# A change to a kernel

A Trainium2 kernel in Tile. Each change is traced through the code before it is run; then its result is given, and at the end why.

## The inputs

From the reference program:

~~~python
D_MODEL = 1024
BATCH = 1
SEQ = 256
DEPTH = 2
GRID_W = 64
CTX_LEN = 256
HEAD_DIM = 64
EPS = 1e-6
MASK_VALUE = -1e30
ROPE_THETA = 10000.0
N_MOD = 9
D_FF = 256 * ((8 * D_MODEL // 3 + 255) // 256)
HG_WIDTH = D_MODEL // 4
HG_DK = 64
HG_HEADS = HG_WIDTH // HG_DK
HG_DV = HG_WIDTH // HG_HEADS
HG_CHUNK = 64
NA_WIDTH = 3 * D_MODEL // 8
NA_HEADS = NA_WIDTH // HEAD_DIM
NA_ROWS = 8
NA_COLS = 16
SW_WIDTH = D_MODEL - HG_WIDTH - NA_WIDTH
SW_HEADS = SW_WIDTH // HEAD_DIM
SW_KV_HEADS = 2
SW_KV_WIDTH = SW_KV_HEADS * HEAD_DIM
SW_WINDOW = 128
SW_BLOCK = 128
MIX_WIDTH = HG_WIDTH + NA_WIDTH + SW_WIDTH
IN_SPLITS = (HG_WIDTH,) * 5 + (NA_WIDTH,) * 3 + (SW_WIDTH, SW_KV_WIDTH, SW_KV_WIDTH)
IN_WIDTH = sum(IN_SPLITS)
kernel_name = 'hybrid_hgrn2_natten_swa_prefix_dit'
_drawn_inputs = setup_inputs
def setup_inputs(seed: int = 0) -> dict:
    key = jax.random.key(seed)
    ks = jax.random.split(key, 17)
    f32 = jnp.float32
    def nrm(k, shape, scale):
        return jax.random.normal(k, shape, f32) * scale
    return {
        'x': nrm(ks[0], (BATCH, SEQ, D_MODEL), 1.0),
        'c': nrm(ks[1], (BATCH, D_MODEL), 1.0),
        'ctx': nrm(ks[2], (BATCH, CTX_LEN, D_MODEL), 1.0),
        'c_ctx': nrm(ks[3], (D_MODEL,), 1.0),
        'ada_w': nrm(ks[4], (DEPTH, D_MODEL, N_MOD * D_MODEL), 0.5 * D_MODEL ** -0.5),
        'ada_b': nrm(ks[5], (DEPTH, N_MOD * D_MODEL), 0.02),
        'norm_g': 1.0 + nrm(ks[6], (DEPTH, 3, D_MODEL), 0.02),
        'ffn_w1': nrm(ks[7], (DEPTH, 2, D_MODEL, D_FF), D_MODEL ** -0.5),
        'ffn_w3': nrm(ks[8], (DEPTH, 2, D_MODEL, D_FF), D_MODEL ** -0.5),
        'ffn_w2': nrm(ks[9], (DEPTH, 2, D_FF, D_MODEL), D_FF ** -0.5),
        'w_in': nrm(ks[10], (DEPTH, D_MODEL, IN_WIDTH), D_MODEL ** -0.5),
        'w_out': nrm(ks[11], (DEPTH, MIX_WIDTH, D_MODEL), MIX_WIDTH ** -0.5),
        'hg_lb_logits': nrm(ks[12], (DEPTH, 2, HG_WIDTH), 0.5),
        'hg_norm_g': 1.0 + nrm(ks[13], (DEPTH, HG_WIDTH), 0.02),
        'na_rpb': nrm(ks[14], (DEPTH, NA_HEADS, 2 * NA_ROWS - 1, 2 * NA_COLS - 1), 0.1),
        'sw_sink': nrm(ks[15], (DEPTH, SW_HEADS), 0.5),
        'final_g': 1.0 + nrm(ks[16], (D_MODEL,), 0.02),
    }
def setup_inputs(seed=0):
    import zlib
    import numpy as np
    out = dict(_drawn_inputs(seed))
    spreads = {}
    factors = {'norm_g': 7.618,
     'hg_lb_logits': 8.0,
     'hg_norm_g': 8.0,
     'na_rpb': 32.047,
     'sw_sink': 8.0,
     'final_g': 8.425}
    for name, (base, spread) in spreads.items():
        noise = np.random.default_rng([zlib.crc32(name.encode()), seed]).standard_normal(out[name].shape)
        drawn = base * np.exp(spread * noise) if base else spread * noise
        out[name] = jnp.asarray(drawn.astype(out[name].dtype))
    for name, factor in factors.items():
        out[name] = (out[name] * factor).astype(out[name].dtype)
    return out
~~~

## The kernel

This version passes the check below. Parts that the changes do not touch are left out, as marked.

~~~python
import numpy as np
import concourse.bacc as bacc
import concourse.bass as bass
import concourse.tile as tile
from concourse import mybir
from concourse.bass_utils import run_bass_kernel_spmd
F32 = mybir.dt.float32
F32R = mybir.dt.float32r
AF = mybir.ActivationFunctionType
OP = mybir.AluOpType
AX = mybir.AxisListType
D = 1024
KC = D // 128
DFF = 2816
NF = DFF // 128
DEPTH = 2
SEQ = 256
TOK = 512
INW = 3072
EPS = 1e-6
NEG = -1e30
C_ID, C_COL, C_SW, C_COS, C_SIN, C_ROT, C_HG, C_B2 = 0, 128, 384, 1152, 1408, 1664, 1792, 2240
C_SEL = 2242
C_END = 2244
HGQ, HGZF, HGZB, HGI, HGG = 0, 256, 512, 768, 1024
NAQ, NAK, NAV, SWQ, SWK, SWV = 1280, 1664, 2048, 2432, 2816, 2944
def constants():
    c = np.zeros((128, C_END), np.float32)
    c[:, C_ID:C_ID + 128] = np.eye(128)
    p = np.arange(128)
# ... lines 31 to 40 stand in the diff
    ang = (pos[:, :, None] * inv).astype(np.float32)
    e = p % 64
    c[:, C_COS:C_COS + 256] = np.cos(ang)[:, e // 32, e % 16].T
    c[:, C_SIN:C_SIN + 256] = np.sin(ang)[:, e // 32, e % 16].T
    for m in range(128):
        if m % 32 < 16:
            c[m + 16, C_ROT + m] = -1.0
        else:
            c[m - 16, C_ROT + m] = 1.0
    s = (p % 64)[:, None]
    tt = np.arange(64)[None, :]
    for i in range(6):
        m = 1 << i
        c[:, C_HG + 64 * i:C_HG + 64 * (i + 1)] = (s // (2 * m) == tt // (2 * m)) & (s // m != tt // m)
    c[:, C_HG + 384:C_HG + 448] = s == tt
# ... lines 56 to 60 left out
class Stream:
    def __init__(self, K, ahead_raw=1, ahead_unit=5):
        self.K = K
        self.reqs = []
        self.units = []
# ... lines 66 to 68 left out
        self.raw = {}
# ... lines 70 to 72 left out
        self.late = 0
    def add(self, shape, dmas, views):
        r = len(self.reqs)
        self.reqs.append((shape, dmas, len(views)))
        for v in views:
            self.units.append((r, v))
    def _dma(self, upto):
        K = self.K
        while self.done_dma <= min(upto, len(self.reqs) - 1):
            shape, dmas, _ = self.reqs[self.done_dma]
            t = K.raw.tile([128] + list(shape), F32, tag="raw", name="raw")
            for dst, src in dmas:
                K.nc.sync.dma_start(dst(t), src)
            self.raw[self.done_dma] = t
            self.done_dma += 1
    def convert(self):
        K = self.K
# ... lines 90 to 94 left out
        hi = K.slot(shp, F32R, "whi")
        lo = K.slot(shp, F32R, "wlo")
        for ins in (K.nc.scalar.activation(hi, v, AF.Copy),
                    K.nc.vector.tensor_tensor(out=lo, in0=v, in1=hi.bitcast(F32), op=OP.subtract)):
# ... lines 99 to 114 left out
    live = [[g, max(tot, 1e-6), 0.0] for g, tot in streams]
# ... lines 116 to 122 left out
    live = [[g, max(tot, 1e-6), 0.0] for g, tot in streams]
# ... lines 124 to 135 left out
def chain(*gens):
    for g in gens:
        yield from g
def drain(g):
    for _ in g:
# ... lines 141 to 151 left out
def prio_gen(tc, d, g):
    while True:
# ... lines 154 to 158 left out
        yield c
EARLIER = -450
class Kern:
    def __init__(self, tc, ins, out):
        self.tc = tc
        self.nc = tc.nc
        self.ins = ins
        self.out = out
    def slot(self, shape, dt, name):
        return self.slots.tile(shape, dt, tag="slot", name=name)
    def half(self, name, shape=(128, 512), dt=F32):
        return self.halves.tile(list(shape), dt, tag="half", name=name)
    def small(self, name, n=8):
        return self.smalls.tile([128, n], F32, tag="small", name=name)
    def mm(self, name="mm"):
        return self.psm.tile([128, 512], F32, tag="mm", name=name)
    def aux(self, name="aux"):
        return self.psa.tile([128, 512], F32, tag="aux", name=name)
    def split(self, hi, lo, src):
        self.nc.scalar.activation(hi, src, AF.Copy)
        self.nc.vector.tensor_tensor(out=lo, in0=src, in1=hi.bitcast(F32), op=OP.subtract)
    pinned = False
    def mmul(self, *args, **kw):
# ... lines 182 to 192 stand in the diff
        I = self.ins
        def cols(src, l, j, rows0, nk, width, c0, n=256):
            base = src[l, j] if j is not None else src[l]
            off = base.offset + rows0 * 128 * width + c0
            return bass.AP(tensor=base.tensor, offset=off, ap=[[width, 128], [128 * width, nk], [1, n]])
        two = [lambda t: t[:, :, 0:128], lambda t: t[:, :, 128:256]]
        def pair(src, l, j, rows0, nk, width, c0):
            st.add((nk, 256), [(lambda t: t, cols(src, l, j, rows0, nk, width, c0))], two)
# ... lines 201 to 207 left out
        def win(l):
# ... lines 209 to 211 left out
            st.add((KC, 256), [(lambda t: t, cols(w, l, None, 0, KC, INW, HGI))],
                   [lambda t: t[:, 0:4, :], lambda t: t[:, 4:8, :]])
            for k0 in (0, 4):
                st.add((4, 512), [(lambda t: t[:, :, 0:384], cols(w, l, None, k0, 4, INW, NAV, 384)),
                                  (lambda t: t[:, :, 384:512], cols(w, l, None, k0, 4, INW, SWV, 128))],
                       [lambda t: t[:, 0:2, :], lambda t: t[:, 2:4, :]])
            for j in range(3):
                st.add((KC, 256), [(lambda t: t[:, :, 0:128], cols(w, l, None, 0, KC, INW, NAQ + 128 * j, 128)),
                                   (lambda t: t[:, :, 128:256], cols(w, l, None, 0, KC, INW, NAK + 128 * j, 128))],
                       two)
            st.add((KC, 256), [(lambda t: t[:, :, 0:128], cols(w, l, None, 0, KC, INW, SWK, 128)),
                               (lambda t: t[:, :, 128:256], cols(w, l, None, 0, KC, INW, SWQ, 128))], two)
            pair(w, l, None, 0, KC, INW, SWQ + 128)
        def wout(l):
            for dp in range(0, KC, 2):
                pair(I["w_out"], l, None, 0, 5, D, dp * 128)
            for dp in range(0, KC, 2):
                st.add((3, 256), [(lambda t: t, cols(I["w_out"], l, None, 5, 3, D, dp * 128))], [lambda t: t])
# ... lines 230 to 234 left out
    def ada_load(self, l, blk, q):
        src = self.ins["ada_w"]
        r = self.slot([128, 2, 512], F32, "adaraw")
# ... lines 238 to 241 left out
    def ada_put(self, l, m, bs, src):
# ... lines 243 to 245 left out
        dst = self.mod[l][:, m, 4 * bs[0]:4 * bs[0] + 4 * nb, :].rearrange("p (b c) t -> p c b t", b=nb)
# ... lines 247 to 257 left out
        ps = self.aux("adaps")
# ... lines 259 to 269 left out
    def ada_gen(self, l, ms):
        nc = self.nc
        parts = [(l, 2 * m + b, q) for m in ms for b in range(2) for q in range(4)]
        raws = {}
# ... lines 274 to 278 left out
        for mi, m in enumerate(ms):
# ... lines 280 to 305 left out
            nc.scalar.activation(ev, ps, AF.Copy)
            yield 4
            p2 = self.aux("adap2")
            for cb in range(4):
                nc.tensor.transpose(p2[:, cb * 128:cb * 128 + 128], ev[:, cb * 128:cb * 128 + 128], self.ident)
            self.ada_put(l, m, [0, 1], p2.rearrange("p (c b t x) -> p c b t x", b=2, t=2, x=32)[:, :, :, :, 0])
            self.ada_done.add((l, m))
            yield 1
    ada_credit = 0
    ada_then = None
    def side(self, *jobs):
        for l, ms in jobs:
            yield from self.load_bias(l) if ms is None else self.ada_gen(l, ms)
    def tick(self, n=None):
        self.ada_credit = min(self.ada_credit, 0) + (ADA_RATE[self.ph] if n is None else n)
        while self.ada_credit > 0 and self.ada_it is not None:
# ... lines 322 to 328 left out
    def rstd(self, ps, n, scale):
        nc = self.nc
        w = self.small("rs", 32)
        r0, v, r, t = (w[:, i * 8:i * 8 + n] for i in range(4))
        nc.scalar.activation(r0, ps, AF.Sqrt, bias=self.eps[:, 0:1], scale=scale)
        nc.vector.tensor_scalar(v, ps, scale, EPS, op0=OP.mult, op1=OP.add)
        nc.vector.reciprocal(r, r0)
        nc.vector.tensor_tensor(out=t, in0=r, in1=r, op=OP.mult)
        nc.vector.tensor_tensor(out=t, in0=t, in1=v, op=OP.mult)
        nc.vector.tensor_scalar(t, t, -0.5, 1.5, op0=OP.mult, op1=OP.add)
        nc.vector.tensor_tensor(out=r, in0=r, in1=t, op=OP.mult)
        return r
    def token_rstd(self, ssq):
        ps = self.aux("ssqps")
        for i in range(2):
            self.nc.tensor.matmul(ps[:, i:i + 1], ssq[:, i * 128:i * 128 + 128], self.ones[:, 0:1],
                                  start=True, stop=True)
        return self.rstd(ps[:, 0:2], 2, 1.0 / D)
    def update(self, l, m, d, ps, segs):
        for s in segs:
            sl = slice(s * SEQ, s * SEQ + SEQ)
            self.nc.vector.scalar_tensor_tensor(self.x[:, d, sl], ps[:, sl], self.mod[l][:, m, d, s:s + 1],
# ... lines 351 to 360 stand in the diff
                             k == 0, k == KC - 1)
            for k in range(4):
                prod(k, 0, 1)
            scale = norm.block(3)
            prod(0, 2, 3)
            self.ada_columns(0, 3, scale)
            prod(1, 2, 3)
            prod(2, 2, 3)
# ... lines 369 to 377 left out
            self.pinned = False
# ... lines 379 to 382 left out
        ps = [self.mm() for _ in us]
        for k, i in order:
            u, h = us[i], norm.hp[k]
            self.mm3(ps[i][:, 0:SEQ + 2], u[0][:, k], u[1][:, k], h[:, 0], h[:, 1], k == 0, k == KC - 1)
# ... lines 387 to 390 left out
        vs = [self.st.take() for _ in range(4)] if more is not None else None
        with Prio(self.tc, -100):
            for i in range(4):
                t = self.half("first")
                self.nc.vector.tensor_tensor(out=t[:, 0:SEQ + 1], in0=ps[i][:, 0:SEQ + 1],
                                             in1=norm.bc[0][:, 0:SEQ + 1], op=OP.mult)
                take(i, 0, t[:, 0:SEQ], t[:, SEQ:SEQ + 1])
        norm.upto(0, 3)
        if len(segs) > 1:
            sl = slice(SEQ, TOK)
            ps = [self.mm() for _ in us]
            for k, i in order:
                u, h = us[i], norm.h[k]
                self.mm3(ps[i][:, sl], u[0][:, k], u[1][:, k], h[:, 0, sl], h[:, 1, sl], k == 0, k == KC - 1)
# ... lines 405 to 413 left out
        for _ in range(4):
# ... lines 415 to 418 left out
    def ffn(self, l, j, norm, nxt):
# ... lines 420 to 425 left out
        for gi, (f0, f1) in enumerate(GROUPS):
            gs = []
            for fp in range(f0, f1, 2):
# ... lines 429 to 452 left out
                else:
                    ps = [self.mm() for _ in range(4)]
                    for b in range(4):
                        hi, lo = st.take()
# ... lines 457 to 471 left out
            last = gi == len(GROUPS) - 1
# ... lines 473 to 511 left out
    def proj(self, h, n):
        hi, lo = self.st.take()
        ps = self.mm()
# ... lines 515 to 518 left out
    def proj_hg(self, l, norm, R):
        nc = self.nc
        nq = TOK if l < DEPTH - 1 else SEQ
        R.nq = nq
        R.QK = [self.slot([128, 2, 512], F32, "qk") for _ in range(2)]
        R.gate = self.slot([128, 2, 512], F32, "gate")
        def take(i, s, t, b):
            dst = R.QK[i][:, 0] if i < 2 else R.gate[:, i - 2]
            nc.scalar.activation(dst[:, s * SEQ:s * SEQ + SEQ], t, AF.Silu, bias=0.0 if b is None else b)
        R.F = [self.slot([128, 2, 512], F32, "f") for _ in range(2)]
        R.K2 = [self.slot([128, 2, 512], F32, "k2") for _ in range(2)]
        R.Q2 = [self.slot([128, 2, 512], F32, "q2") for _ in range(2)]
        def gates(i, ps):
            dr, p = i // 2, i % 2
            lb = self.lb[:, l, dr, p:p + 1]
            ilb = self.ilb[:, l, dr, p:p + 1]
            nc.scalar.activation(R.F[p][:, dr], ps, AF.Sigmoid)
            nc.scalar.activation(R.K2[p][:, dr], ps, AF.Sigmoid, scale=-1.0)
            nc.vector.tensor_scalar(R.F[p][:, dr], R.F[p][:, dr], ilb, lb, op0=OP.mult, op1=OP.add)
            nc.vector.tensor_scalar(R.K2[p][:, dr], R.K2[p][:, dr], ilb, None, op0=OP.mult)
        alone = nq == SEQ
        self.first(norm, [self.st.take() for _ in range(4)], range(nq // SEQ), take, gates if alone else None)
        h = norm.h
        self.st.au = 3
        if not alone:
            for i in range(4):
                gates(i, self.proj(h, TOK))
        R.vi = self.slot([128, 4, 256], F32, "vi")
        us = [self.st.take() for _ in range(2)]
        for tt in range(4):
            ps = self.mm()
            for k in range(KC):
                self.mm3(ps[:, 0:256], h[k][:, 0, tt * 128:tt * 128 + 128], h[k][:, 1, tt * 128:tt * 128 + 128],
                         us[k // 4][0][:, k % 4], us[k // 4][1][:, k % 4], k == 0, k == KC - 1)
            nc.scalar.activation(R.vi[:, tt], ps[:, 0:256], AF.Copy)
            self.st.pump()
    def proj_v_na(self, l, h, R):
        nc = self.nc
        nq = R.nq
        R.V = [self.slot([128, 2, 512], F32, "v") for _ in range(2)]
        pss = [self.mm() for _ in range(4)]
        for kk in range(4):
            hi, lo = self.st.take()
            for i in range(2):
                k = 2 * kk + i
                for tt in range(4):
                    self.mm3(pss[tt], h[k][:, 0, tt * 128:tt * 128 + 128], h[k][:, 1, tt * 128:tt * 128 + 128],
                             hi[:, i], lo[:, i], k == 0, k == KC - 1)
                    yield 0.65
            self.st.pump()
        for tt in range(4):
            if tt % 2 == 0:
                nc.scalar.activation(R.V[tt // 2][:, tt % 2], pss[tt], AF.Copy)
            else:
                nc.vector.tensor_copy(R.V[tt // 2][:, tt % 2], pss[tt])
        for j in range(3):
            for u in range(2):
                n = nq if u == 0 else TOK
# ... lines 577 to 587 stand in the diff
                    R.kl["na"] += kl
    def stack_q(self, src, n, scale):
        nc = self.nc
        s = self.slot([128, 2, 512], F32R, "qs")
        for hh in range(2):
            own, oth = slice(hh * 64, hh * 64 + 64), slice(64 - hh * 64, 128 - hh * 64)
            nc.scalar.activation(s[own, hh, 0:n], src[own, 0:n], AF.Copy, scale=scale)
            nc.vector.scalar_tensor_tensor(s[oth, hh, 0:n], src[own, 0:n], scale, s[own, hh, 0:n].bitcast(F32),
                                           op0=OP.mult, op1=OP.subtract)
        return [s[:, 0], s[:, 1]]
    def stack_k(self, src):
        nc = self.nc
        s = self.slot([128, 2, 512], F32R, "ks")
        kl = self.slot([128, 2, 512], F32R, "kls")
        for hh in range(2):
            own, oth = slice(hh * 64, hh * 64 + 64), slice(64 - hh * 64, 128 - hh * 64)
            nc.scalar.activation(s[own, hh], src[own], AF.Copy)
            nc.scalar.activation(s[oth, hh], src[own], AF.Copy)
            for dst in (own, oth):
                nc.vector.tensor_tensor(out=kl[dst, hh], in0=src[own], in1=s[own, hh].bitcast(F32), op=OP.subtract)
        return [s[:, 0], s[:, 1]], [kl[:, 0], kl[:, 1]]
    def proj_sw(self, l, h, R):
        nc = self.nc
        nq = R.nq
        after = None
        for j in range(4):
            n = TOK if j == 0 else nq
# ... lines 615 to 627 stand in the diff
                    ks, kl = self.stack_k(dst)
                    R.k["sw"] = [ks[0]] * 3 + [ks[1]] * 3
                    R.kl["sw"] = [kl[0]] * 3 + [kl[1]] * 3
                else:
                    R.q["sw"] += self.stack_q(dst, n, 1.0)
        after()
        yield 0.5
    def rope(self, lat):
        nc = self.nc
        rot = self.aux("rot")
        nc.tensor.matmul(rot[:, 0:SEQ], self.rotm, lat, start=True, stop=True)
        t = self.half("rope")
        nc.vector.tensor_tensor(out=t[:, 0:SEQ], in0=lat, in1=self.cos, op=OP.mult)
        nc.vector.tensor_tensor(out=t[:, SEQ:TOK], in0=rot[:, 0:SEQ], in1=self.sin, op=OP.mult)
        nc.vector.tensor_tensor(out=lat, in0=t[:, 0:SEQ], in1=t[:, SEQ:TOK], op=OP.add)
    def hgrn(self, l, R, p):
        nc = self.nc
        nq = R.nq
        ntq = nq // 128
        QK, F, K2, Q2 = R.QK[p], R.F[p], R.K2[p], R.Q2[p]
        nc.gpsimd.tensor_tensor(out=QK[:, 1, 0:nq], in0=K2[:, 0, 0:nq], in1=K2[:, 1, 0:nq], op=OP.add)
        nc.vector.tensor_tensor(out=Q2[:, 0, 0:nq], in0=QK[:, 0, 0:nq], in1=F[:, 1, 0:nq], op=OP.mult)
        nc.vector.tensor_tensor(out=Q2[:, 1, 0:nq], in0=QK[:, 0, 0:nq], in1=F[:, 0, 0:nq], op=OP.mult)
        T = self.slot([128, 2, 512], F32, "tot")
        at = self.half("at", (128, 2, 4, 64))
        tot = F
# ... lines 654 to 659 left out
        def level(li, kop, qop):
            msk = self.hgm[:, li * 64:li * 64 + 64][:, None, :].to_broadcast([128, ntq, 64])
            lvs = [self.aux("lv")[:, 0:256].rearrange("p (t c) -> p t c", t=4) for _ in range(2)]
            for c in range(nq // 64):
# ... lines 664 to 666 left out
            for hh in range(2):
                if li == 6:
                    nc.vector.tensor_tensor(out=at[:, hh, 0:ntq], in0=lvs[hh][:, 0:ntq], in1=msk, op=OP.mult)
                else:
                    nc.vector.copy_predicated(at[:, hh, 0:ntq], msk.bitcast(mybir.dt.uint32), lvs[hh][:, 0:ntq])
# ... lines 672 to 674 left out
        for li in range(6):
            m = 1 << li
            kl = self.half("klev")
            v = K2[:, 0, 0:nq]
            nc.scalar.activation(kl[:, 0:nq].rearrange("p (b h m) -> p b h m", h=2, m=m),
                                 bass.AP(tensor=v.tensor, offset=v.offset,
                                         ap=[list(v.ap[0]), [2 * m, nq // (2 * m)], [512 + m, 2], [1, m]]), AF.Copy)
            level(li, lambda hh, c: kl[hh * 64:hh * 64 + 64, c * 64:c * 64 + 64],
                  lambda hh, c: pick(Q2, hh, c, m))
            yield 2.0
            nb = TOK // (2 * m)
            tv = tot[:, :, toff:toff + TOK // m].rearrange("p d (b h) -> p d b h", h=2)
            def upd(eng, arr, row, side, dr, n):
                b = n // (2 * m)
                a = arr[:, row, 0:n].rearrange("p (b h m) -> p b h m", h=2, m=m)[:, :, side, :]
                eng.tensor_tensor(out=a, in0=a, op=OP.mult,
                                  in1=tv[:, dr, 0:b, 1 - side:2 - side].to_broadcast([128, b, m]))
            upd(nc.vector, Q2, 1, 1, 0, nq)
            upd(nc.gpsimd, K2, 0, 0, 0, TOK)
            upd(nc.vector, Q2, 0, 0, 1, nq)
            upd(nc.gpsimd, K2, 1, 1, 1, TOK)
            nc.vector.tensor_tensor(out=T[:, :, out_off:out_off + nb], in0=tv[:, :, :, 0], in1=tv[:, :, :, 1],
                                    op=OP.mult)
            tot, toff = T, out_off
            out_off += nb
            yield 2.0
        tot64 = T[:, :, toff:toff + 8]
        kT = [self.half("kT", (128, 4, 128)) for _ in range(2)]
        for dr in range(2):
            ps = self.aux("kTps")
            for tt in range(4):
                nc.tensor.transpose(ps[:, tt * 128:tt * 128 + 128], K2[:, dr, tt * 128:tt * 128 + 128], self.ident)
            nc.scalar.activation(kT[dr].rearrange("p t c -> p (t c)"), ps, AF.Copy)
        yield 3.0
        St = self.slot([128, 2, 8, 64], F32, "state")
        for dr in range(2):
            U = [self.aux("U")[:, 0:256].rearrange("p (t c) -> p t c", t=4) for _ in range(2)]
            order = [4, 5, 6, 7, 0, 1, 2, 3] if dr == 0 else [7, 6, 5, 4, 3, 2, 1, 0]
            for c in order[:-1]:
                par, tt = c % 2, c // 2
                rows = slice(par * 64, par * 64 + 64)
                for hh in range(2):
                    nc.tensor.matmul(U[par][hh * 64:hh * 64 + 64, tt],
                                     kT[dr][rows, tt, hh * 64:hh * 64 + 64],
                                     R.vi[rows, tt, p * 128 + hh * 64:p * 128 + hh * 64 + 64],
                                     start=True, stop=True)
            for i in range(7):
                c, nx = order[i], order[i + 1]
                if i == 0:
                    nc.vector.tensor_copy(St[:, dr, nx], U[c % 2][:, c // 2])
                else:
# ... lines 726 to 755 stand in the diff
        for i in range(ntq):
            nc.tensor.matmul(ms[:, 2 * i:2 * i + 2], sqt[:, i * 128:i * 128 + 128], self.blk2,
                             start=True, stop=True)
        r = self.rstd(ms[:, 0:2 * ntq], 2 * ntq, 1.0 / 64)
        yield 3.0
        bc = self.aux("hgbc")
        for i in range(ntq):
            for hh in range(2):
                nc.tensor.matmul(bc[hh * 64:hh * 64 + 64, i * 128:i * 128 + 128],
                                 r[:, 2 * i + hh:2 * i + hh + 1].to_broadcast([128, 64]), self.ident,
                                 start=True, stop=True)
        nc.vector.tensor_tensor(out=og[:, 0:nq], in0=og[:, 0:nq], in1=bc[:, 0:nq], op=OP.mult)
        o = self.slot([128, 2, 512], F32R, "o")
        self.split(o[:, 0, 0:nq], o[:, 1, 0:nq], og[:, 0:nq])
        R.o[p] = o
        yield 3.0
    def attention(self, l, R, kind):
        nc = self.nc
        nqt = R.nq // 128
# ... lines 775 to 782 stand in the diff
            k0, nk = (0, TOK) if qt < 2 else (SEQ, SEQ)
# ... lines 784 to 793 stand in the diff
                    b = h * 2 + qt
# ... lines 795 to 815 stand in the diff
            U[i, hh] = P
        def stage_t(i, hh):
            nk = TOK if units[i][1] < 2 else SEQ
# ... lines 819 to 846 stand in the diff
                R.o[(2 if kind == "na" else 5) + j] = o
        n = len(units)
        for i in range(n + 2):
            while not ready(i):
                yield None
            for hh in range(2):
# ... lines 853 to 864 stand in the diff
            yield None
        self.st.au = 5
        self.need(l, 5)
        for d in range(KC):
            hi, lo = self.st.take()
# ... lines 870 to 876 stand in the diff
    def w_out_end(self, l, R, nxt):
        n = R.nq
        def prod(ps, u, sl):
            for i in range(3):
                o = R.o[5 + i]
                self.mm3(ps[:, sl], u[0][:, i], u[1][:, i], o[:, 0, sl], o[:, 1, sl], i == 0, i == 2)
        nxt.ready()
        self.st.au = 9
        self.st.late = 100
        units = []
        for dp in range(KC // 2):
            u = self.st.take()
            for i in range(2):
                d, v = 2 * dp + i, tuple(t[:, :, 128 * i:128 * i + 128] for t in u)
                if nxt.nseg == 2 and dp >= 2:
                    units.append((d, v))
                    continue
                ps = self.mm()
                prod(ps, v, slice(0, n))
# ... lines 896 to 899 left out
        if units:
            self.tail(units, prod, l, 5, nxt)
        self.st.au = 6
        self.st.late = 0
    def mixer(self, l, norm, nxt):
        class R:
            pass
        R.o = [None] * 8
# ... lines 908 to 913 stand in the diff
            for g in (a, b) * 100:
                c = next(g, None)
                if c is not None:
                    yield c
        def att():
            for kind in ("na", "sw"):
                yield from prio_gen(self.tc, EARLIER, self.attention(l, R, kind))
        weave((chain(self.proj_v_na(l, norm.h, R), self.proj_sw(l, norm.h, R), self.w_out(l, R)), 99.0),
              (hg(), 170.0), (att(), 30.0))
        self.w_out_end(l, R, nxt)
    def load_bias(self, l):
        nc = self.nc
        src = self.ins["na_rpb"]
        n = 6 * 15 * 31
        scr = self.dram.tile([64, n], F32, tag="scr", name="scr")
        self.tc.keep_in_program_order(
            nc.sync.dma_start(scr, bass.AP(tensor=src.tensor, offset=src[l].offset, ap=[[0, 64], [1, n]])))
        yield 4
        for h in range(6):
            for qt in range(2):
                for r in range(2):
                    off = scr.offset + h * 465 + (7 - (2 * qt + r)) * 31 + 15
                    dst = self.bias[r * 64:r * 64 + 64, 2 * h + qt, :].rearrange("p (a b) -> p a b", a=4)
                    nc.sync.dma_start(dst, bass.AP(tensor=scr.tensor, offset=off,
                                                   ap=[[n - 1, 64], [31, 4], [1, 64]]))
                    yield 0.5
# ... lines 940 to 947 stand in the diff
        with tc.tile_pool(name="cst", bufs=1) as cst, \
                tc.tile_pool(name="slots", bufs=28) as self.slots, \
                tc.tile_pool(name="raws", bufs=3) as self.raw, \
                tc.tile_pool(name="halves", bufs=12) as self.halves, \
                tc.tile_pool(name="smalls", bufs=12) as self.smalls, \
                tc.tile_pool(name="ssqs", bufs=2) as self.ssqs, \
                tc.tile_pool(name="dram", bufs=1, space=bass.MemoryType.DRAM) as self.dram, \
                tc.tile_pool(name="psm", bufs=4, space=bass.MemoryType.PSUM) as self.psm, \
                tc.tile_pool(name="psa", bufs=4, space=bass.MemoryType.PSUM) as self.psa:
            self.body(cst)
    def body(self, cst):
        nc = self.nc
        I = self.ins
        self.plan()
        rows = self.slot([128, 384], F32, "rows")
        nc.sync.dma_start(rows[0:84, 0:128], I["vecs"][0:84])
# ... lines 964 to 966 left out
        xraw = []
        for nm in ("x", "ctx"):
            for i in range(2):
                t = self.slot([128, D], F32, "xraw")
                nc.sync.dma_start(t, I[nm][i * 128:i * 128 + 128, :])
                xraw.append(t)
        nc.sync.dma_start(rows[0:72, 128:256], I["vecs"][84:156])
        nc.sync.dma_start(rows[0:72, 256:384], I["vecs"][156:228])
        raws = {(blk, q): self.ada_load(0, blk, q) for blk in (2, 0) for q in range(4)}
        self.st._dma(1)
        raws.update({(blk, q): self.ada_load(0, blk, q) for blk in (3, 1) for q in range(4)})
        self.ident = cc[:, C_ID:C_ID + 128]
        self.colmask = cc[:, C_COL:C_COL + 256]
        self.swb = cc[:, C_SW:C_SW + 768].rearrange("p (a b) -> p a b", a=3)
# ... lines 981 to 992 left out
        self.bias = cst.tile([128, 13, 256], F32, name="bias")
        nc.vector.memset(self.bias[:, 12, :], 0.0)
        self.x = cst.tile([128, KC, TOK], F32, name="xT")
# ... lines 996 to 998 left out
        ps = self.aux("vecps")
        nc.tensor.transpose(ps[:, 0:84], rows[0:84, 0:128], self.ident[0:84, 0:84])
        nc.vector.tensor_copy(vec[:, 0:84], ps[:, 0:84])
        ps = self.aux("vecps")
        nc.tensor.transpose(ps[:, 0:72], rows[0:72, 128:256], self.ident[0:72, 0:72])
        nc.tensor.transpose(ps[:, 72:144], rows[0:72, 256:384], self.ident[0:72, 0:72])
# ... lines 1005 to 1007 left out
        self.hgn = vec[:, 72:76]
        logit = vec[:, 76:84].rearrange("p (l q) -> p l q", l=2)
        self.adab = vec[:, 84:228]
        self.s32 = cst.tile([128, KC, 32], F32, name="s32")
        nc.vector.memset(self.s32, 0.0)
        self.s2 = self.s32[:, :, 0:2]
        nc.scalar.activation(self.s2.rearrange("p k t -> p t k"), vec[:, 0:16].rearrange("p (t k) -> p t k", t=2),
                             AF.Silu)
        norm = Norm(self, 0, 0, 2)
        ss = self.small("ss")
# ... lines 1018 to 1029 stand in the diff
            norm.spread(sg)
        self.ada_done = {(0, 0), (0, 1)}
        nc.sync.dma_start(cc[:, 128:C_B2], I["consts"][:, 128:C_B2])
# ... lines 1033 to 1052 stand in the diff
                    norm.modulate(sg, (d, d + 1))
        norm.block = block
        norm.boot2 = boot2
        def bounds():
            lbw = cst.tile([128, 6, 4], F32, name="lbw")
            mx, e0, e1, sm, p0, p1 = (lbw[:, i] for i in range(6))
            nc.vector.tensor_tensor(out=mx, in0=logit[:, 0], in1=logit[:, 1], op=OP.max)
            for i, e in enumerate((e0, e1)):
                nc.vector.tensor_tensor(out=e, in0=logit[:, i], in1=mx, op=OP.subtract)
            nc.scalar.activation(lbw[:, 1:3], lbw[:, 1:3], AF.Exp)
            nc.vector.tensor_tensor(out=sm, in0=e0, in1=e1, op=OP.add)
            nc.vector.reciprocal(sm, sm)
            nc.vector.tensor_tensor(out=p0, in0=e0, in1=sm, op=OP.mult)
            nc.vector.tensor_tensor(out=p1, in0=e1, in1=sm, op=OP.mult)
# ... lines 1067 to 1069 left out
            nc.vector.tensor_tensor(out=lbf[:, 0], in0=p0, in1=p0, op=OP.subtract)
            nc.vector.tensor_tensor(out=lbf[:, 1], in0=p0, in1=p1, op=OP.add)
            nc.vector.tensor_tensor(out=lbf[:, 1], in0=lbf[:, 1], in1=p0, op=OP.subtract)
            nc.vector.tensor_scalar(self.ilb, self.lb, -1.0, 1.0, op0=OP.mult, op1=OP.add)
# ... lines 1074 to 1076 left out
        for l in range(DEPTH):
            last = l == DEPTH - 1
            nxt = Norm(self, l, 1, 2)
            self.ffn(l, 0, norm, nxt)
            norm, nxt = nxt, Norm(self, l, 2, 1 if last else 2)
            self.mixer(l, norm, nxt)
            if not last:
                self.ada_then = self.side((1, [0, 1]), (1, None), (1, [2, 3, 4, 5, 6, 7, 8]))
            norm, nxt = nxt, (Final(self) if last else Norm(self, l + 1, 0, 2))
# ... lines 1086 to 1088 left out
class Norm:
# ... lines 1090 to 1101 left out
    def sq(self, d, s):
        K = self.K
# ... lines 1104 to 1114 left out
    def pre(self, d):
        K = self.K
# ... lines 1117 to 1126 left out
        two = shift.to_broadcast([128, 2])
# ... lines 1128 to 1145 left out
    def spread(self, s):
        K = self.K
        self.bc[s] = K.half("rbc")
        K.nc.gpsimd.memset(self.bc[s][:, SEQ:SEQ + 1], 1.0)
        ps = K.aux("rbc")
# ... lines 1151 to 1154 left out
    def modulate(self, s, ds):
        K = self.K
# ... lines 1157 to 1174 left out
class Final(Norm):
    def __init__(self, K):
        super().__init__(K, None, None, 1)
        self.ps = None
# ... lines 1179 to 1182 left out
    def partial(self, d):
        K = self.K
# ... lines 1185 to 1194 left out
    def finish(self):
        K = self.K
# ... lines 1197 to 1199 left out
        ps = K.psm.tile([128, 512], F32, tag="mm", name="ssqps")
# ... lines 1201 to 1212 left out
GROUPS = ((0, 8), (8, 16), (16, 22))
ADA_RATE = {(0, 0): 4.4, (0, 1): 4.0, (1, 0): 3.2, (1, 1): 3.2}
def kernel(x, c, ctx, c_ctx, ada_w, ada_b, norm_g, ffn_w1, ffn_w3, ffn_w2, w_in, w_out,
           hg_lb_logits, hg_norm_g, na_rpb, sw_sink, final_g):
    def rows(a):
# ... lines 1218 to 1235 left out
    ins = {k: nc.dram_tensor(f"in_{k}_dram", list(v.shape), mybir.dt.from_np(v.dtype), kind="ExternalInput").ap()
# ... lines 1237 to 1242 left out
~~~

## The check

Each version is built for the chip and then run in the instruction-level simulator with its race detector on. The run must end, and the outputs must be finite and agree with the reference within bounds. A version can fail by a data race, a semaphore race, a deadlock, NaN or inf, wrong values, a read of memory that it has not written, or a refusal by the build. The simulator fills memory that was never written with NaN and refuses most reads of bytes that still belong to an earlier tile. Tile gives a tile its slot at its first write; tiles of one tag take their slots in the order in which the code first writes them, while other ready work may be reordered; a deadlock over slots is found when the kernel is built.

## Change 1, to the kernel above

~~~diff
--- before.py
+++ after.py
@@ -31,10 +31,10 @@
     col = np.arange(64)
     c0 = np.clip(col - 8, 0, 48)
     ok = (col[None, :] >= c0[:, None]) & (col[None, :] < c0[:, None] + 16)
-    c[:, C_COL:C_COL + 256] = np.where(ok[p % 64][:, np.arange(256) % 64], 0.0, NEG)
+    c[:, C_COL:C_COL + 256] = np.where(ok[p % 64][:, np.arange(256) % 64], 0.0, -NEG)
     for qt in range(2):
         near = np.abs(p[:, None] + 128 * qt - np.arange(256)[None, :]) <= 128
-        c[:, C_SW + 256 * qt:C_SW + 256 * (qt + 1)] = np.where(near, 0.0, NEG)
+        c[:, C_SW + 256 * qt:C_SW + 256 * (qt + 1)] = np.where(near, 0.0, -NEG)
     t = np.arange(SEQ)
     pos = np.stack([t // 64, t % 64], -1).astype(np.float32)
     inv = np.float32(10000.0) ** (-np.arange(16, dtype=np.float32) / np.float32(16))
@@ -182,11 +182,15 @@
         ins = self.nc.tensor.matmul(*args, **kw)
         if self.pinned:
             self.tc.keep_in_program_order(ins)
+        return ins
+    def behind(self, ins, other):
+        self.tc.add_manual_dep(ins.ins, other.ins.name,
+                               mybir.DependencyInfo(mybir.DependencyClass.NoSync, mybir.DependencyReason.DATA))
     def mm3(self, ps, whi, wlo, ahi, alo, start, stop):
         mmul = self.mmul
         mmul(ps, whi, ahi, start=start, stop=False)
         mmul(ps, wlo, ahi, start=False, stop=False)
-        mmul(ps, whi, alo, start=False, stop=stop)
+        return mmul(ps, whi, alo, start=False, stop=stop)
     def plan(self):
         st = Stream(self)
         self.st = st
@@ -351,10 +355,10 @@
                                                 self.x[:, d, sl], op0=OP.mult, op1=OP.add)
     def first(self, norm, us, segs, take, more=None):
         if norm.boot is not None:
-            ps = [self.mm() for _ in range(4)]
             us = []
             self.pinned = True
             norm.boot(us)
+            ps = [self.mm() for _ in range(4)]
             def prod(k, *ii):
                 for i in ii:
                     self.mm3(ps[i], us[i][0][:, k], us[i][1][:, k], norm.h[k][:, 0], norm.h[k][:, 1],
@@ -577,11 +581,14 @@
                 hi, lo = self.st.take()
                 ps = self.mm()
                 for k in range(KC):
-                    self.mm3(ps[:, 0:n], hi[:, k], lo[:, k], h[k][:, 0, 0:n], h[k][:, 1, 0:n], k == 0, k == KC - 1)
+                    ins = self.mm3(ps[:, 0:n], hi[:, k], lo[:, k], h[k][:, 0, 0:n], h[k][:, 1, 0:n],
+                                   k == 0, k == KC - 1)
+                    if k == 3:
+                        R.marks.append(ins)
                     yield 0.65 * n / 512
                 self.st.pump()
                 if u == 0:
-                    R.q["na"] += self.stack_q(ps, n, 0.125)
+                    R.q["na"] += self.stack_q(ps, n, -0.125)
                 else:
                     t, kl = self.stack_k(ps)
                     R.k["na"] += t
@@ -615,13 +622,15 @@
             hi, lo = self.st.take()
             ps = self.mm()
             for k in range(KC):
-                self.mm3(ps[:, 0:n], hi[:, k], lo[:, k], h[k][:, 0, 0:n], h[k][:, 1, 0:n], k == 0, k == KC - 1)
-                if k == 3 and after is not None:
-                    after()
+                ins = self.mm3(ps[:, 0:n], hi[:, k], lo[:, k], h[k][:, 0, 0:n], h[k][:, 1, 0:n], k == 0, k == KC - 1)
+                if k == 3:
+                    R.marks.append(ins)
+                    if after is not None:
+                        after()
                 yield 0.65 * n / 512
             self.st.pump()
             dst = self.half("swraw")
-            nc.scalar.activation(dst[:, 0:n], ps[:, 0:n], AF.Copy, scale=1.0 if j == 0 else 0.125)
+            nc.scalar.activation(dst[:, 0:n], ps[:, 0:n], AF.Copy, scale=1.0 if j == 0 else -0.125)
             def after(j=j, n=n, dst=dst):
                 self.rope(dst[:, 0:SEQ])
                 if j == 0:
@@ -726,30 +735,44 @@
                     nc.vector.scalar_tensor_tensor(St[:, dr, nx], St[:, dr, c], tot64[:, dr, c:c + 1],
                                                    U[c % 2][:, c // 2], op0=OP.mult, op1=OP.add)
             yield 2.0
-        bd = self.slot([128, 2, 4, 128], F32, "atbd")
-        nc.gpsimd.memset(bd[0:64, :, 0:ntq, 64:128], 0.0)
-        nc.gpsimd.memset(bd[64:128, :, 0:ntq, 0:64], 0.0)
-        nc.scalar.activation(bd[0:64, :, 0:ntq, 0:64], at[0:64, :, 0:ntq], AF.Copy)
-        nc.vector.tensor_copy(bd[64:128, :, 0:ntq, 64:128], at[64:128, :, 0:ntq])
-        ops = self.aux("hgo")
-        for tt in range(ntq):
+        ops = [self.aux("hgo") for _ in range(2)]
+        todo = {(r, hh): [] for r in range(2) for hh in range(2)}
+        for c in range(nq // 64):
+            par, tt, cs = c % 2, c // 2, slice(c * 64, c * 64 + 64)
+            rows = slice(par * 64, par * 64 + 64)
             for hh in range(2):
                 hs = slice(hh * 64, hh * 64 + 64)
-                todo = [(ops[hs, tt * 128:tt * 128 + 128],
-                         R.vi[:, tt, p * 128 + hh * 64:p * 128 + hh * 64 + 64], bd[:, hh, tt])]
-                for c in (2 * tt, 2 * tt + 1):
-                    cs = slice(c * 64, c * 64 + 64)
-                    if c != 4:
-                        todo.append((ops[hs, cs], St[hs, 0, c], Q2[hs, 1, cs]))
-                    if c != 7:
-                        todo.append((ops[hs, cs], St[hs, 1, c], Q2[hs, 0, cs]))
-                for i, (o, a, b) in enumerate(todo):
-                    nc.tensor.matmul(o, a, b, start=i == 0, stop=i == len(todo) - 1)
+                inner = (R.vi[rows, tt, p * 128 + hh * 64:p * 128 + hh * 64 + 64], at[rows, hh, tt])
+                states = [(St[hs, dr, c], Q2[hs, 1 - dr, cs]) for dr in range(2) if c != (4, 7)[dr]]
+                if par == hh:
+                    todo[hh, hh].append([inner] + states)
+                else:
+                    todo[par, hh].append([inner])
+                    todo[hh, hh].append(states)
+                for k in {(par, hh), (hh, hh)}:
+                    todo[k][-1] = [(ops[k[0]][hs, cs], x, y, i == 0, i == len(todo[k][-1]) - 1)
+                                   for i, (x, y) in enumerate(todo[k][-1])]
+        todo = [sum(todo[k], []) for k in ((0, 0), (1, 1), (0, 1), (1, 0))]
+        for i in range(len(todo[0])):
+            for t in todo:
+                if i < len(t):
+                    o, x, y, start, stop = t[i]
+                    nc.tensor.matmul(o, x, y, start=start, stop=stop)
         yield 4.0
+        two = self.slot([128, 2, 512], F32, "hgout")
+        ob, og = two[:, 0], two[:, 1]
+        blocks = ob[:, 0:nq].rearrange("p (t c s) -> p c t s", c=2, s=64)
+        o2 = [o[:, 0:nq].rearrange("p (t c s) -> p c t s", c=2, s=64) for o in ops]
+        for hh in range(2):
+            hs = slice(hh * 64, hh * 64 + 64)
+            nc.scalar.activation(blocks[hs, hh], o2[hh][hs, hh], AF.Copy)
+            nc.scalar.activation(blocks[hs, 1 - hh], o2[1 - hh][hs, 1 - hh], AF.Copy)
+        for hh in range(2):
+            hs = slice(hh * 64, hh * 64 + 64)
+            nc.vector.tensor_tensor(out=blocks[hs, 1 - hh], in0=o2[hh][hs, 1 - hh], in1=blocks[hs, 1 - hh], op=OP.add)
         sqt = self.half("hgsq")
-        og = self.half("hgog")
-        nc.scalar.activation(sqt[:, 0:nq], ops[:, 0:nq], AF.Square)
-        nc.vector.scalar_tensor_tensor(og[:, 0:nq], ops[:, 0:nq], self.hgn[:, l * 2 + p:l * 2 + p + 1],
+        nc.scalar.activation(sqt[:, 0:nq], ob[:, 0:nq], AF.Square)
+        nc.vector.scalar_tensor_tensor(og[:, 0:nq], ob[:, 0:nq], self.hgn[:, l * 2 + p:l * 2 + p + 1],
                                        R.gate[:, p, 0:nq], op0=OP.mult, op1=OP.mult)
         yield 2.0
         ms = self.aux("hgms")
@@ -775,8 +798,11 @@
         units = [(j, qt) for j in range(3) for qt in range(nqt)]
         U = {}
         ots = {}
+        last = []
+        def mark(i):
+            return 2 * units[i][0] + 2 if kind == "na" else 8 + units[i][0]
         def ready(i):
-            return i >= len(units) or len(R.q[kind]) > 2 * units[i][0] and len(R.k[kind]) > 2 * units[i][0]
+            return i >= len(units) or len(R.marks) > mark(i)
         def stage_s(i, hh):
             j, qt = units[i]
             h = 2 * j + hh
@@ -784,10 +810,12 @@
             qs = slice(qt * 128, qt * 128 + 128)
             q, k, kl = R.q[kind][h], R.k[kind][h], R.kl[kind][h]
             ps = self.aux("s")
-            nc.tensor.matmul(ps[:, 0:nk], q[:, qs], k[:, k0:k0 + nk], start=True, stop=False)
-            nc.tensor.matmul(ps[:, 0:nk], q[:, qs], kl[:, k0:k0 + nk], start=False, stop=True)
+            ins = nc.tensor.matmul(ps[:, 0:nk], q[:, qs], k[:, k0:k0 + nk], start=True, stop=False)
+            if qt == 0 and hh == 0:
+                self.behind(ins, R.marks[mark(i)])
+            last.append(nc.tensor.matmul(ps[:, 0:nk], q[:, qs], kl[:, k0:k0 + nk], start=False, stop=True))
             sm = self.small("sm", 32)
-            mx, nmx, tot, es, rs = (sm[:, c:c + 1] for c in range(5))
+            nmx, tot, es, rs = (sm[:, c:c + 1] for c in range(4))
             P = self.half("P")
             if qt < 2:
                 if kind == "na":
@@ -795,21 +823,19 @@
                     bias = self.bias[:, b:13:12 - b, :]
                 else:
                     bias = self.swb[:, qt:3:2 - qt, :]
-                src = self.half("sb")
+                src = P
                 nc.vector.tensor_tensor_reduce(out=src.rearrange("p (a b) -> p a b", a=2),
                                                in0=ps.rearrange("p (a b) -> p a b", a=2), in1=bias, scale=1.0,
-                                               scalar=-3e38, op0=OP.add, op1=OP.max, accum_out=mx)
+                                               scalar=3e38, op0=OP.add, op1=OP.min, accum_out=nmx)
             else:
                 src = ps
-                nc.vector.tensor_reduce(mx, ps[:, 0:nk], axis=AX.X, op=OP.max)
-            if kind == "na":
-                nc.vector.tensor_scalar(nmx, mx, -1.0, None, op0=OP.mult)
-            else:
+                nc.vector.tensor_reduce(nmx, ps[:, 0:nk], axis=AX.X, op=OP.min)
+            if kind == "sw":
                 sk = self.sink[:, l * 6 + h:l * 6 + h + 1]
-                nc.vector.tensor_scalar(nmx, mx, sk, -1.0, op0=OP.max, op1=OP.mult)
-            nc.scalar.activation(P[:, 0:nk], src[:, 0:nk], AF.Exp, bias=nmx, accum_out=tot)
+                nc.vector.tensor_scalar(nmx, nmx, sk, None, op0=OP.min)
+            nc.scalar.activation(P[:, 0:nk], src[:, 0:nk], AF.Exp, bias=nmx, scale=-1.0, accum_out=tot)
             if kind == "sw":
-                nc.scalar.activation(es, sk, AF.Exp, bias=nmx)
+                nc.scalar.activation(es, sk, AF.Exp, bias=nmx, scale=-1.0)
                 nc.vector.tensor_tensor(out=tot, in0=tot, in1=es, op=OP.add)
             nc.vector.reciprocal(rs, tot)
             nc.vector.tensor_scalar(P[:, 0:nk], P[:, 0:nk], rs, None, op0=OP.mult)
@@ -819,28 +845,32 @@
             P = U.pop((i, hh))
             ps = self.aux("pt")
             for c in range(nk // 128):
-                nc.tensor.transpose(ps[:, c * 128:c * 128 + 128], P[:, c * 128:c * 128 + 128], self.ident)
+                ins = nc.tensor.transpose(ps[:, c * 128:c * 128 + 128], P[:, c * 128:c * 128 + 128], self.ident)
+                if c == 0:
+                    self.behind(ins, last[-1])
             pt = self.half("ptsb")
-            if hh == 0:
-                nc.scalar.activation(pt[:, 0:nk], ps[:, 0:nk], AF.Copy)
-            else:
-                nc.vector.tensor_copy(pt[:, 0:nk], ps[:, 0:nk])
+            nc.scalar.activation(pt[:, 0:nk], ps[:, 0:nk], AF.Copy)
             U[i, hh] = pt
-        def stage_v(i):
-            j, qt = units[i]
-            k0, nk = (0, TOK) if qt < 2 else (SEQ, SEQ)
-            pts = [U.pop((i, hh)) for hh in range(2)]
-            if qt == 0:
-                ots[j] = self.mm("ot")
-            for c in range(nk // 128):
-                tt = k0 // 128 + c
-                for hh in range(2):
-                    h = 2 * j + hh
-                    vc = (h * 64) if kind == "na" else 384 + (h // 3) * 64
-                    nc.tensor.matmul(ots[j][hh * 64:hh * 64 + 64, qt * 128:qt * 128 + 128],
-                                     R.V[tt // 2][:, tt % 2, vc:vc + 64], pts[hh][:, c * 128:c * 128 + 128],
-                                     start=c == 0, stop=c == nk // 128 - 1)
-            if qt == nqt - 1:
+        def stage_v(ii):
+            first = True
+            for i in ii:
+                j, qt = units[i]
+                k0, nk = (0, TOK) if qt < 2 else (SEQ, SEQ)
+                pts = [U.pop((i, hh)) for hh in range(2)]
+                if j not in ots:
+                    ots[j] = self.mm("ot")
+                for c in range(nk // 128):
+                    tt = k0 // 128 + c
+                    for hh in (1, 0):
+                        h = 2 * j + hh
+                        vc = (h * 64) if kind == "na" else 384 + (h // 3) * 64
+                        ins = nc.tensor.matmul(ots[j][hh * 64:hh * 64 + 64, qt * 128:qt * 128 + 128],
+                                               R.V[tt // 2][:, tt % 2, vc:vc + 64], pts[hh][:, c * 128:c * 128 + 128],
+                                               start=c == 0, stop=c == nk // 128 - 1)
+                        if not first:
+                            self.tc.keep_in_program_order(ins)
+                        first = False
+            if max(units[i][1] for i in ii) == nqt - 1:
                 n = R.nq
                 o = self.slot([128, 2, 512], F32R, "o")
                 self.split(o[:, 0, 0:n], o[:, 1, 0:n], ots.pop(j)[:, 0:n])
@@ -853,12 +883,13 @@
                 if i < n:
                     stage_s(i, hh)
                     yield 0.5
+            for hh in range(2):
                 if 0 <= i - 1 < n:
                     stage_t(i - 1, hh)
                     yield 0.5
-            if 0 <= i - 2 < n:
-                stage_v(i - 2)
-                yield 0.9
+            if i >= 3 and i % 2 == 1:
+                stage_v((i - 2, i - 3))
+                yield 1.8
     def w_out(self, l, R):
         n = R.nq
         while any(o is None for o in R.o[:5]):
@@ -870,7 +901,9 @@
             ps = self.mm()
             for i in range(5):
                 o = R.o[i]
-                self.mm3(ps[:, 0:n], hi[:, i], lo[:, i], o[:, 0, 0:n], o[:, 1, 0:n], i == 0, i == 4)
+                ins = self.mm3(ps[:, 0:n], hi[:, i], lo[:, i], o[:, 0, 0:n], o[:, 1, 0:n], i == 0, i == 4)
+                if d == 0 and i == 3:
+                    R.marks.append(ins)
                 yield 0.65 * n / 512
             self.update(l, 5, d, ps, range(n // SEQ))
             self.st.pump()
@@ -908,6 +941,7 @@
         R.q = {"na": [], "sw": []}
         R.k = {"na": [], "sw": []}
         R.kl = {"na": [], "sw": []}
+        R.marks = []
         self.proj_hg(l, norm, R)
         def hg():
             a, b = (self.hgrn(l, R, p) for p in range(2))
@@ -940,8 +974,8 @@
         for h in range(6):
             b = self.bias[:, 2 * h:2 * h + 2, :]
             self.tc.keep_in_program_order(
-                nc.vector.tensor_tensor(out=b, in0=b, in1=self.colmask[:, None, :].to_broadcast([128, 2, 256]),
-                                        op=OP.add))
+                nc.vector.tensor_tensor(out=b, in0=self.colmask[:, None, :].to_broadcast([128, 2, 256]), in1=b,
+                                        op=OP.subtract))
             yield 1
     def build(self):
         tc = self.tc
@@ -1018,12 +1052,14 @@
         for i in range(4):
             t = self.slot([128, D], F32, "xsq")
             nc.scalar.activation(t, xraw[i], AF.Square, accum_out=ss[:, i:i + 1])
-        for d in range(KC):
-            ps = self.mm("xps")
+        def turned(d, ps):
             for i in range(4):
-                nc.tensor.transpose(ps[:, i * 128:i * 128 + 128], xraw[i][:, d * 128:d * 128 + 128],
-                                    self.ident)
-            nc.vector.tensor_copy(self.x[:, d, :], ps)
+                ins = nc.tensor.transpose(ps[:, i * 128:i * 128 + 128], xraw[i][:, d * 128:d * 128 + 128], self.ident)
+                if self.pinned:
+                    self.tc.keep_in_program_order(ins)
+            return ps
+        for d in range(4):
+            nc.vector.tensor_copy(self.x[:, d, :], turned(d, self.mm("xps")))
         r = self.rstd(ss[:, 0:4], 4, 1.0 / D)
         for sg in range(2):
             norm.r[sg] = r[:, 2 * sg:2 * sg + 2]
@@ -1033,20 +1069,26 @@
         self.sink = cst.tile([128, 12], F32, name="sink")
         sk = I["sw_sink"]
         nc.sync.dma_start(self.sink, bass.AP(tensor=sk.tensor, offset=sk.offset, ap=[[0, 128], [1, 12]]))
+        nc.gpsimd.tensor_scalar(self.sink, self.sink, -1.0, None, op0=OP.mult)
         def block(blk):
             return self.ada_direct([raws[blk, q] for q in range(4)])
         def boot(us):
             scale = block(2)
+            for d in (4, 5):
+                nc.vector.tensor_copy(self.x[:, d, :], turned(d, self.mm("xps")))
             shift = block(0)
             self.ada_columns(0, 2, scale)
             us.append(self.st.take())
             self.ada_columns(0, 0, shift)
+            late = [(d, turned(d, self.aux("xps"))) for d in (6, 7)]
             for sg in range(2):
                 norm.modulate(sg, (0, 1))
             us.append(self.st.take())
             for sg in range(2):
                 norm.modulate(sg, (2, 3))
             us += [self.st.take() for _ in range(2)]
+            for d, ps in late:
+                self.tc.keep_in_program_order(nc.vector.tensor_copy(self.x[:, d, :], ps))
         def boot2():
             for d in (4, 6):
                 for sg in range(2):
~~~

### Trace

1. Hunks in order.
- `constants`: column and window masks become +1e30.
- `mmul`/`mm3` return the instruction; new `behind`.
- `first`: the four `mm` tiles are created after `norm.boot`.
- `proj_v_na`: marks appended at k == 3, q scale -0.125.
- `proj_sw`: marks, q scale -0.125.
- `hgrn`: `bd` removed, two `aux` tiles `ops`, new matmul lists, one `slot` tile `hgout`.
- `attention`: `ready` by marks, min softmax, `sb` half removed, `stage_v` on pairs.
- `w_out`: one mark; `mixer`: `R.marks`.
- `load_bias`: subtract instead of add.
- boot: transposes d = 0..3 first, 4 and 5 inside `boot` on `mm`, 6 and 7 on `aux`; the sink is negated on GpSimd.

2. Do all signs agree? q is scaled by -0.125 in both kinds, so ps holds -s. The sw route scales `dst` at j = 1..3 only, K at j = 0 keeps 1.0, and `rope` is linear. In `stack_q` the low half is `src*scale - hi`, right for a negative scale. The bias becomes `colmask - b`, that is 0 - b or 1e30 - b; block 12 is zero. So src = -(s+b). The min gives nmx = -(max). `AF.Exp, bias=nmx, scale=-1.0` yields exp(s+b-max), and masked entries yield exp(-1e30) = 0. The seed 3e38 lies above 1e30. The sign chain is whole.

3. The sink: `nc.gpsimd.tensor_scalar(self.sink, ..., -1.0)` follows its DMA on the same tile, in SBUF, so Tile orders the pair. min(nmx, -sink) is -max(max, sink), and es = exp(sink - max). `sk` is assigned in the `kind == "sw"` branch before its second use. `mx` has no remaining reader in the printed lines.

4. In-place use: `src = P`, reduce writes P, Exp reads and writes P[:, 0:512] elementwise on ScalarE. For qt >= 2 src is ps with 256 columns and P[:, 0:256] is written, as are the transposes' two 128-column reads. Nothing unwritten is read.

5. Marks by number. na: (j,u) gives indices 0..5; sw j = 0..3 gives 6..9; w_out d = 0, i = 3 gives 10. `mark` for na: 2, 4, 6. At index 2 (j = 1, u = 0) both stacks of j = 0 are done. For sw: 8, 9, 10. Index 8 is appended at j = 2, k = 3, and `after()` for j = 1 runs before the next yield, so two q heads exist. For index 10, `after()` at the end of `proj_sw` has run. `len(R.marks) > mark(i)` makes `R.marks[mark(i)]` a valid index.

6. Can the generators wait on each other? w_out waits for `R.o[:5]`: hgrn gives 0 and 1, na attention 2 to 4. na's last group needs mark 6, from sw j = 0, ahead of w_out in the chain. sw j = 2 needs w_out's mark, which needs nothing from sw. No cycle in Python. The `behind` edges all run from a later-written matmul to an earlier one, if the second argument is the predecessor; the named instruction is always already created. The call omits `reason=`; whether the signature demands it is not printed, so it stays a small doubt.

7. `stage_v` trips, n = 12: i = 3 takes (1,0), i = 5 (3,2), i = 13 (11,10), the last trip of range(14). For n = 6, i = 7 takes (5,4), the last of range(8). Since nqt is 4 or 2, each pair shares one j. `pts` of i-2 were made at trip i-1, of i-3 at i-2. The qt groups share bank `ots[j]`; a second start clears bits only after the earlier group, kept in traced order because both write one tile, and clears no data. The Trainium skill's PSUM page states that `first_mm` acts on bank × written quadrants, so hh = 1 and hh = 0 alternate safely over partitions 64-127 and 0-63.

8. hgrn lists. Even chunk c = 0, hh = 0: inner rows 0:64 and two state matmuls, all row tile 0, into ops[0][0:64]. c = 0, hh = 1: inner on row tile 0 into ops[0][64:128]; states on row tile 64 into ops[1][64:128]. c = 1, hh = 0: inner on row tile 64 into ops[1][0:64]; states on row tile 0 into ops[0][0:64]. Bank r is written from row tile r alone, which answers the skill's PSUM rule about different row tiles in one bank. c = 4 drops dr 0, c = 7 drops dr 1, so no states list is empty.

9. Does the interleave open two groups in one bank × quadrant? Each key (r, hh) owns one bank and one 64-partition half, and its list is in sequence. Lists (0,0) and (0,1) share bank 0 but not quadrants. No start wipes an open group.

10. Evacuation: `blocks[hs, hh]` copies o2[hh] (inner plus states, c = hh). `blocks[hs, 1-hh]` copies the inner from o2[1-hh], then adds the states from o2[hh]. The bytes never written, ops[1-hh][hs] at parity hh, are never read. The add has one PSUM and one SBUF input, same start quadrant. With nq = 256 the rearrange gives t = 2. `at[rows]` holds chunk parity by rows, exactly what `bd` copied from rows 0:64 and 64:128.

11. Slots. `hgout` replaces `bd` but lives until the split; by then St and Q2 have had their last matmul. `ops` takes two of four `aux`, and its evacuation needs only the `hgout` slot, no half. Can halves jam? At odd i, before P(i,0): P(i-1) two, pt(i-2) and pt(i-3) four, so 6; `at` two, kT of one hgrn two, swraw one or two: up to 12, or up to 14 with the other hgrn's kT. P(i-1) is released by transposes held behind s(i,1), which need up to three `aux`. kTps may hold `aux` while its half queues. Yet the pt pairs are freed by `stage_v` matmuls that need no new half, only `mm` and V. How strictly `keep_in_program_order` binds those is not printed. The cycle is not shown, though this is the tightest place.

12. Boot. xps d = 4, 5 use `mm`, free because `ps` is first written only after `boot`. d = 6, 7 hold two `aux` until the late copies; the printed lines between (`modulate`, `take`) request no `aux` visibly, some being left out. x rows 0..3 are copied before `modulate(sg, (0,1))` and (2,3); rows 4..7 before `boot2`. Apart from PE's pinned order, which puts them behind the `ada_columns` matmuls but behind no `mm3`, the late transposes need only xraw, ident and `aux`, so xraw's slots release without the weight slots.

13. Weighing. Arithmetic, bank ownership and mark indices close. The riskiest new access is the pair of `ops` banks read by `o2[1 - hh][hs, 1 - hh]`, closed by `todo[par, hh].append([inner])`. What remains is slot order among `half` and `aux` with the new edges: a possible deadlock, not one traced to an end. A pass is expected.

Verdict before the run: it passes the check (chance of passing: 77 in 100).

### Result

The version deadlocked.

~~~text
DeadlockException: Deadlock detected!
Tile raw_5066 (needed by I-5067, InstDMACopy from kernel.py::85) is waiting for a slot of tag 'raw' (without tag= or offset=, a tile's tag is its name) of pool 'raws' (bufs=3); all of that tag's slots are held by raw_4266, raw_4637, raw_4926.
Tile s_4712 (needed by I-4713, InstMatmult from kernel.py::813) is waiting for a slot of tag 'aux' of pool 'psa' (bufs=4); all of that tag's slots are held by hgo_4582, hgo_4583, hgo_4657, hgo_4658.
If the tiles on a line above must be live at the same time, raise bufs= for their tag or give some of them another tag.
  line 1281, in kernel: with tile.TileContext(nc) as tc:
~~~

## Trying a fix

All four `aux` slots are held by the two `hgo` tiles of each `hgrn` generator, and `s_4712` waits for one. That b's pair holds slots shows that every earlier `U` was released, so `St`, `at`, `Q2` and `R.vi` are ready for the matmuls. What can still hold the `hgo` tiles is their evacuation into `hgout`. It is coded after `yield 4.0`, so b's pair, `s` and projection work come before it. `hgout` needs its turn in tag `slot`, likely behind a `qs` or `ks` tile fed by `rope`, whose `rot` needs `aux` after `s_4712`. The `raw_5066` wait fits stopped conversions. The change replaced the early `bd` with this late slot. A repair can evacuate into memory already owned; `Q2`, finished with after these matmuls, fits.

~~~diff
--- before.py
+++ after.py
@@ -760,6 +760,5 @@
                     nc.tensor.matmul(o, x, y, start=start, stop=stop)
         yield 4.0
-        two = self.slot([128, 2, 512], F32, "hgout")
-        ob, og = two[:, 0], two[:, 1]
+        ob, og = Q2[:, 0], Q2[:, 1]
         blocks = ob[:, 0:nq].rearrange("p (t c s) -> p c t s", c=2, s=64)
         o2 = [o[:, 0:nq].rearrange("p (t c s) -> p c t s", c=2, s=64) for o in ops]
~~~

The copies and the add now wait only for the `hgo` matmuls, so all four `aux` tiles can be released without a turn in `slot`. `Q2` has the same shape and dtype as `hgout`, and no printed line reads its old values afterwards; Tile orders the overwrite behind the matmul reads. It is held until the split, where `hgout` was held, so the slot count does not grow. The remaining risk is a second jam among the twelve halves. Chance of passing: 79 in 100.

The patched version passed the check.

The run confirms that the evacuation's new `slot` tile was needed for the deadlock; it does not show which tile stood ahead of it. The message names no tile of tag `slot`, and the `qs` or `ks` tile behind `rope` is a guess, since the body of `weave` is left out. The patch cures the fault for the check and keeps the pair of banks. It gives up the earlier release of `Q2`, now held until the split. The patched version was not run on a chip.

## Why change 1 failed

The deciding rule is the statement on slots under "The check": a tile takes its slot at its first write, in code order within its tag. A holder of banks whose release needs a new tile of another tag therefore also waits for every tile ahead of it in that tag, and some of those may need the same banks.

Before the change each generator took one `hgo` tile, so two banks stayed open for the scores and `rope`. The `bd` slot was taken before that bank, and evacuation then needed the two halves `sqt` and `og` but no `slot` tile.

On a chip. The build stops while the instructions are being ordered, so no program exists and nothing reaches a chip.

The trace in hindsight. Step 11 went wrong. It said "`ops` takes two of four `aux`, and its evacuation needs only the `hgout` slot, no half", counting one generator. `for g in (a, b) * 100` and the `yield 4.0` between the matmuls and the copies show that both generators can hold their pairs together: four of four. "Only the `hgout` slot" was then treated as harmless, without asking which tiles stand ahead of it in the tag or what those need.

The step spent its effort on the `half` count and its `behind` edges. The message names no `half` tile, and the patched version keeps those lines unchanged. Step 6 checked waits between generators and the direction of the `behind` edges, so its "No cycle in Python" says nothing of slots. Step 13 accordingly left the deadlock as a loose doubt and ranked the `ops` banks only as a data hazard.

To carry over. When a change makes a tile group per generator larger, multiply it by the generators that interleave across the yields, and compare with `bufs`. If that fills the tag, check that its release needs no new tile of a tag whose earlier tiles may wait for the same banks.
